# A change to a kernel

A Trainium2 kernel in raw Bass. Each change is traced through the code before it is run; then its result is given, and at the end why.

## The inputs

From the reference program:

~~~python
D_MODEL = 1024
BATCH = 1
SEQ = 256
DEPTH = 2
CHUNK = 64
N_EVEN = (DEPTH + 1) // 2
N_ODD = DEPTH // 2
EPS = 1e-6
ROPE_THETA = 10000.0
GM_GROUPS = 4
GM_GROUP_DIM = 128
GM_WIDTH = GM_GROUPS * GM_GROUP_DIM
GM_BLOCK = 128
MLA_HEADS = 8
MLA_Q_RANK = 384
MLA_KV_RANK = 256
MLA_NOPE = 64
MLA_ROPE = 32
MLA_V = 64
MLA_QK = MLA_NOPE + MLA_ROPE
ATTN_BLOCK = 128
EVEN_IN = 2 * GM_WIDTH + MLA_Q_RANK + MLA_KV_RANK + MLA_ROPE
EVEN_MIX = GM_WIDTH + MLA_HEADS * MLA_V
RET_HEADS = 4
RET_QK = 256
RET_V = 512
ODD_IN = 2 * RET_HEADS * RET_QK + 2 * RET_HEADS * RET_V
ODD_MIX = RET_HEADS * RET_V
D_FF = -(-8 * D_MODEL // (3 * 256)) * 256
D_FF_2 = 4096
LN_EPS = 1e-5
NORM_EPS = 1e-6
H_A = 4
DK_A = 128
DV_A = 128
CONV_K = 4
A_QK = H_A * DK_A
A_V = H_A * DV_A
H_B = 4
D_B = 128
B_PREV = 8
REL_CLIP = 128
B_W = H_B * D_B
H_C = 8
HKV_C = 2
G_C = H_C // HKV_C
D_C = 64
WINDOW = 128
C_PREV = WINDOW // CHUNK
C_Q = H_C * D_C
C_KV = HKV_C * D_C
N_BRANCH = 3
D_IN = sum(IN_SPLITS)
def setup_inputs(seed=0):
    out = dict(first_inputs(seed))
    for name, value in second_inputs(seed + 1).items():
        if name != "x":
            out[name + "_2"] = value
    return out
def setup_inputs(seed=0):
    import zlib
    import numpy as np
    out = dict(_drawn_inputs(seed))
    spreads = {}
    factors = {'mla_q_a_norm': 4.038,
     'mla_kv_a_norm': 2.821,
     'mla_k_norm': 3.88,
     'b_in_2': 8.0,
     'a_log_2': 4.578,
     'gdn_norm_g_2': 43.766,
     'rel_bias_2': 29.594,
     'sinks_2': 186.88,
     'b_gate_2': 8.0,
     'dt_bias_2': 2.832,
     'w_br_c_2': 2.714}
    for name, (base, spread) in spreads.items():
        noise = np.random.default_rng([zlib.crc32(name.encode()), seed]).standard_normal(out[name].shape)
        drawn = base * np.exp(spread * noise) if base else spread * noise
        out[name] = jnp.asarray(drawn.astype(out[name].dtype))
    for name, factor in factors.items():
        out[name] = (out[name] * factor).astype(out[name].dtype)
    return out
~~~

## The kernel

This version passes the check below. Parts that the changes do not touch are left out, as marked.

~~~python
from contextlib import ExitStack
import concourse.bass as bass
from concourse import mybir
import numpy as np
F32 = mybir.dt.float32
F32R = mybir.dt.float32r
U8 = mybir.dt.uint8
ALU = mybir.AluOpType
ACT = mybir.ActivationFunctionType
AX = mybir.AxisListType.X
NRAW, NHL, CW = 6, 5, 1024
ALPHA = float(4.0 ** 0.25)
# ... lines 13 to 34 left out
NBLK = BLK * 128
# ... lines 36 to 67 left out
ORDER = weight_order()
# ... lines 69 to 82 left out
AT = {key: c for c, key in enumerate(ORDER)}
# ... lines 84 to 87 left out
        self.h, self.n, self.plan, self.at = h, 0, plan, {}
    def up(self, *key, by=1):
        self.n += by
        assert key not in self.at, key
        self.at[key] = self.n
        return by
# ... lines 94 to 98 left out
    def wait_ge(self, sig, *key):
        v = sig.of(*key)
        if self.seen.get(sig, 0) < v:
            self.seen[sig] = v
            self.e.wait_ge(sig.h, v)
# ... lines 104 to 143 left out
class Carve:
    def __init__(self, arena, size, at=0):
        self.arena, self.size, self.at = arena, size, at
    def get(self, *shape):
        n = int(np.prod(shape))
        v = self.arena[:, self.at:self.at + n]
        self.at += n
        assert self.at <= self.size, (self.at, self.size)
        if len(shape) == 2:
            v = v.rearrange("p (a b) -> p a b", b=shape[1])
        if len(shape) == 3:
            v = v.rearrange("p (a b c) -> p a b c", b=shape[1], c=shape[2])
        return v
def lay_memory(nc, ctx, plan):
# ... lines 158 to 166 left out
    at = -(-nc.sbuf_base // 64) * 64
    t12 = sb("t12", [128, 2048 + 128 + 16])
    m.t1, m.t2 = (t12[:, 1024 * i:1024 * i + 1024].rearrange("p (a b) -> p a b", b=256) for i in range(2))
    blk = nc.alloc_sbuf_tensor_at("blk", [128, NBLK + 128], F32R, offset=at, align_bytes=64)
# ... lines 171 to 173 left out
    m.pk = sb("pk", [128, NPACK])
    m.cst = sb("cst", [128, 768])
    m.lvm = sb("lvm", [128, 5, 128], U8)
    m.rowc = sb("rowc", [128, 704])
    m.epsc = sb("epsc", [128, 5])
# ... lines 179 to 183 left out
    nar = (left() if callable(left) else left) // 4 - 40 - 4096
    nar = min(nar, 21696)
    at = nc.sbuf_base
    at = -(-at // 64) * 64
    region = sb("region", [128, 4096 + nar + 16])
    m.H = nc.alloc_sbuf_tensor_at("H", [128, 32, 2, 256], F32R, offset=at, align_bytes=64)
    m.RX = nc.alloc_sbuf_tensor_at("RX", [128, 8, 2, 258], F32R, offset=at + 65536, align_bytes=64)
# ... lines 191 to 193 left out
    arena = region[:, 4112:]
    m.ps = [ctx.enter_context(nc.psum_tensor(f"ps{i}", [128, 512], F32)) for i in range(8)]
    m.ident, m.ones = m.cst[:, 0:128], m.cst[:, 128:256]
    m.Ucum, m.nSU, m.NEGU = m.cst[:, 256:384], m.cst[:, 384:512], m.cst[:, 512:640]
    m.own16 = m.cst[:, 640:768]
    m.sqs = [m.t1[:, 0:2, :], m.t1[:, 2:4, :], m.t2[:, 0:2, :], m.t2[:, 2:4, :]]
# ... lines 200 to 212 left out
    m.sq, m.rr, m.cs, m.mk, m.twk = c.get(5, 256), c.get(64), c.get(2, 32), c.get(384), c.get(4, 256)
    c = Carve(arena, nar)
    m.oRT, m.oqF, m.okF, m.ovT, m.sg = c.get(2), c.get(8, 256), c.get(8, 256), c.get(2, 2048), c.get(16, 256)
    m.cc, m.ss, m.dtr, m.oAT = c.get(2, 256), c.get(2, 256), c.get(4, 256), c.get(2, 384)
# ... lines 217 to 221 left out
    m.S, m.bb, m.pre, m.cv = c.get(4, 384), c.get(4, 384), c.get(4, 256), c.get(12, 256)
    m.kT, m.vT = c.get(8, 128), c.get(8, 128)
    m.lvf = m.vT[:, 0:5, :]
    m.negd, m.st, m.sm, m.nr, m.zf = c.get(384), c.get(5, 8), c.get(28, 8), c.get(2, 8), c.get(4, 256)
    m.DT, m.nLT, m.AT, m.kbg, m.T, m.TT = (c.get(8, 128) for _ in range(6))
# ... lines 227 to 233 left out
    m.sg4 = m.cv[:, 4:8, :]
    wide = [v.rearrange("p (a b) c -> p a (b c)", b=2) for v in (m.AT, m.kbg)]
    m.pr = [v[:, i, :] for v in (m.pre, wide[0], wide[1]) for i in range(4)]
# ... lines 237 to 247 stand in the diff
SIGNALS = [
    "set",
    "whi",
    "wlo",
    "gemm",
    "trx",
# ... lines 254 to 302 left out
    "dps",
    "dact",
    "ddve",
# ... lines 306 to 314 stand in the diff
    s = m.sig
    ps = m.ps
    side = Sides()
# ... lines 318 to 320 left out
    def take(b, *readers):
        for sig, *key in free[b]:
            w.wait_ge(s[sig], *key)
        free[b] = list(readers)
        return ps[b]
    def mm(out, lhsT, rhs, start=True, stop=True):
        return e.matmul(out, lhsT, rhs, start=start, stop=stop, skip_group_check=True)
    def mm3(out, wh, wl, ah, al, start, stop):
        mm(out, wh, ah, start=start, stop=False)
        mm(out, wl, ah, start=False, stop=False)
        return mm(out, wh, al, start=False, stop=stop)
# ... lines 332 to 339 left out
    def weights(name, i):
        c = used[0]
        used[0] += 1
        assert ORDER[c] == (name, i), (c, ORDER[c], name, i)
        w.wait_ge(s["wlo"], c)
        return m.whi[:, c % NHL, :], m.wlo[:, c % NHL, :]
    def gemm_fm(name, i, out, ah, al, st=None):
        wh, wl = weights(name, i)
# ... lines 348 to 353 left out
    def gemm_wide(name, i, b):
        wh, wl = weights(name, i)
# ... lines 356 to 359 left out
    def gemm_first(st, specs, wide=False, a=m.xx):
        wv = []
        for k in range(8):
            w.wait_ge(s["xlo"], st, k)
            for n, (name, i, out) in enumerate(specs):
                if k == 0:
                    wv.append(weights(name, i))
                wh, wl = wv[n]
# ... lines 368 to 374 left out
    def gemm_tm(name, i0, outs, ah, al, K, kper, n, after=None, st=None):
        one = len(outs) == 1
        for c in range(K // kper):
            wh, wl = weights(name, i0 + c)
            for kk in range(kper):
# ... lines 380 to 382 left out
                for tt in range(2):
                    o = outs[0][:, n * tt:n * tt + n] if one else outs[tt][:, 0:n]
                    sl = slice(tt * 128, tt * 128 + 128)
# ... lines 386 to 391 left out
    def gemm_acc(name, i, ah, al, k, first, readers, half=None):
        wh, wl = weights(name, i)
# ... lines 394 to 402 left out
    def gemm_last(name, i, tag, hb):
        for p in range(4):
            wh, wl = weights(name, i + p)
# ... lines 406 to 412 left out
    def rms_stats(st, RT=False, last=1, bank=7):
# ... lines 414 to 420 left out
        if RT:
            b = take(6, ("root", st, "T"))
            for tt in range(2):
                sl = slice(tt * 128, tt * 128 + 128)
# ... lines 425 to 431 left out
    def layer_norm(st):
        w.wait_ge(s["ysum"], st, 6)
        b = take(6, ("msq", st), ("mean", st))
        mm(b[:, 0:256], m.onm, m.R[:, 0, :], start=True, stop=False)
        w.wait_ge(s["sqsum"], st, 6)
        b2 = take(7, ("var", st))
        mm(b2[:, 0:256], m.onm, m.t8[0], start=True, stop=False)
        w.wait_ge(s["xadd"], st, 7)
        mm(b[:, 0:256], m.onm, m.x[:, 7, :], start=False, stop=True).then_inc(s["stat"].h, s["stat"].up(st, "mean"))
        w.wait_ge(s["xsq"], st, 7)
        mm(b2[:, 0:256], m.onm, m.t8[7], start=False, stop=True).then_inc(s["stat"].h, s["stat"].up(st))
    def gemm_raw(st, spec, at):
# ... lines 444 to 447 left out
        def tile(n, k):
            wh, wl, b = parts[n]
            c = k * 128
            a = m.RX[:, k]
            return mm3(b[:, 0:258], wh[:, c:c + 128], wl[:, c:c + 128], a[:, 0, :], a[:, 1, :], k == 0, k == 7)
        keys, parts = [], []
        w.wait_ge(s["rgl"], st)
        for n in range(4):
# ... lines 456 to 459 left out
            if n == at:
                layer_norm(st)
        w.wait_ge(s["rxl"], st, 7)
        for n in range(4):
            tile(n, 7).then_inc(s["gemm"].h, s["gemm"].up(*keys[n]))
        for n in range(4, 6):
            begin(n)
# ... lines 467 to 472 stand in the diff
                return take(2 * j + g, ("rawm", st, j, g))
            if single(kind, j):
                return take(first_bank(kind, j) + g, ("fmul", st, j) if g else ("silu", st, j))
            return take(first_bank(kind, j) + g, ("fsum", st, j, g))
        if kind == "ln":
            gemm_raw(st, lambda n: (wu if n % 2 else wg, n // 2, bank(n // 2, n % 2)), at)
        else:
            gemm_first(st, [(wu if g else wg, j, bank(j, g)) for j in range(2) for g in range(2)], wide=True)
        if kind == "rms":
            rms_stats(st, bank=3)
        for j in range(3 if kind == "ln" else 2, nt):
            if single(kind, j):
                gemm_fm(wg, j, bank(j, 0)[:, 0:256], xh, xl, st)
                gemm_fm(wu, j, bank(j, 1)[:, 0:256], xh, xl)
# ... lines 487 to 492 stand in the diff
            for k in range(nt):
                if k % 8 == 0:
                    wh, wl = weights(wd, n * down_chunks(nt) + k // 8)
                w.wait_ge(s["hlo"], st, k)
                c = k % 8 * 128
                t = mm2(b, wh[:, c:c + 128], wl[:, c:c + 128], m.H[:, k], k == 0)
                if k % 8 == 7 or k == nt - 1:
                    t.then_inc(s["gemm"].h, s["gemm"].up(wd, n * down_chunks(nt) + k // 8))
            if ln and n == 2:
                centre(then, 4)
# ... lines 503 to 510 left out
    def attend(tag, nh, qf, kf, vf, S, PT, bks, put, ready, go, vready=()):
# ... lines 512 to 543 left out
    def even():
# ... lines 545 to 550 left out
        wh, wl = weights("ew_pe", 0)
# ... lines 552 to 558 left out
        def value(c):
            wh, wl = weights("ew_v", c)
            for kk in range(2):
                k, cols = 2 * c + kk, slice(kk * 512, kk * 512 + 512)
                for tt in range(2):
                    sl = slice(tt * 128, tt * 128 + 128)
# ... lines 565 to 571 left out
        for tt in range(2):
# ... lines 573 to 703 left out
    def hybrid(l):
# ... lines 705 to 852 left out
        def value(hf, banks):
            bv = [take(b, ("pdve", l, "v", hf, tt))[:, 0:VW] for tt, b in enumerate(banks)]
            for k in range(8):
                c0 = k % 3 * VW
                if k % 3 == 0:
                    wh, wl = weights(f"mw_v{l}", 3 * hf + k // 3)
                for tt in range(2):
                    sl = slice(tt * 128, tt * 128 + 128)
# ... lines 861 to 881 left out
        def product(br, p, b, oh, tag, till):
            side.until(lambda: till in flag)
            wh, wl = weights(f"mw_br{l}", br * 4 + p)
            for i in range(2):
                o = b[:, i * 256:i * 256 + 256]
                for k in range(4):
                    w.wait_ge(s["hlo"], tag, l, k // 2 if tag == "b" else k)
# ... lines 889 to 901 left out
        st = f"t{l}"
# ... lines 903 to 910 left out
    for p in range(4):
        b = take(p, ("xadd", "in", p))
        for kk in range(2):
            for tt in range(2):
                t = e.transpose(b[:, kk * 256 + tt * 128:kk * 256 + tt * 128 + 128],
                                m.xtm[:, tt, (2 * p + kk) * 128:(2 * p + kk + 1) * 128], m.ident)
        t.then_inc(s["trx"].h, s["trx"].up("in", p))
    even()
    ffn("f0", "fg0", "fu0", "fd0", 22, "rms", "o", False)
    odd()
    ffn("f1", "fg1", "fu1", "fd1", 22, "rms", "s00", False)
    for l in range(2):
# ... lines 923 to 936 stand in the diff
    ps = m.ps
    side = Sides()
    done = [0, 0]
    x, xh, h1, h2, R = m.x, m.xh, m.h1, m.h2, m.R
    def pk(name, i=0, n=1):
        return m.pk[:, OFF[name] + i:OFF[name] + i + n]
# ... lines 943 to 946 left out
    def upper(c):
# ... lines 948 to 951 left out
        e.activation(m.whi[:, c % NHL, 0:cw], m.raw[:, c % NRAW, 0:cw], ACT.Copy).then_inc(s["whi"].h, s["whi"].up(c))
    def chunk(n=1):
        while done[1] < min(done[0] + NHL, len(ORDER)):
            upper(done[1])
            done[1] += 1
        done[0] += n
    def prefetch(fn):
        e.activation(m.junk, m.epsc[:, 0:1], fn)
# ... lines 960 to 964 left out
    def upper_x(st, gname, k):
        g = {} if gname is None else {"scale": pk(gname, k)}
        e.activation(xh[:, k, :], x[:, k, :], ACT.Copy, **g).then_inc(s["xhi"].h, s["xhi"].up(st, k))
    def rms_parts(st, gname, xin):
# ... lines 969 to 975 left out
        for p in range(4):
            e.activation(m.sqs[p], x[:, 2 * p:2 * p + 2, :], ACT.Square).then_inc(s["xsq"].h, s["xsq"].up(st, p))
    def rms_tile(st, gname, n):
        w.wait_ge(s["xadd"], st, n)
        upper_x(st, gname, n)
        if gname is not None:
            e.activation(m.t8[n], x[:, n, :], ACT.Square).then_inc(s["xsq"].h, s["xsq"].up(st, n))
    def rms_stats(st, RT=False, nxt=None, bank=7):
        w.wait_ge(s["stat"], st)
        w.wait_ge(s["acc"], st)
        e.activation(m.t8[2], ps[bank][:, 0:256], ACT.Sqrt, bias=m.epsc[:, 0:1]).then_inc(
            s["root"].h, s["root"].up(st))
        if RT:
            w.wait_ge(s["stat"], st, "T")
            e.activation(m.epsc[:, 2:4], ps[6][:, 0:2], ACT.Sqrt, bias=m.epsc[:, 0:1]).then_inc(
                s["root"].h, s["root"].up(st, "T"))
        if nxt is not None:
            prefetch(nxt)
    def norm_tile(st, names, n, nz, bank):
# ... lines 995 to 1009 stand in the diff
                square(k)
# ... lines 1011 to 1018 stand in the diff
        e.activation(m.t8[1], ps[6][:, 0:256], ACT.Square).then_inc(s["msq"].h, s["msq"].up(st))
        w.wait_ge(s["var"], st)
        e.activation(m.t8[3], m.t8[2], ACT.Sqrt, bias=m.epsc[:, 1:2]).then_inc(s["root"].h, s["root"].up(st))
# ... lines 1022 to 1034 stand in the diff
        e.activation(v, v, ACT.Identity, bias=pk(bname, k)).then_inc(s["xfull"].h, s["xfull"].up(st, k))
    def ffn(st, wg, wu, wd, nt, kind, tile, bname=None):
        def raw(j):
            return kind == "ln" and j < 3
        def hidden(j):
            w.wait_ge(s["fmul"], st, j)
            e.activation(m.H[:, j, 0, :], m.t2[:, j % 4, :], ACT.Copy, scale=-0.5 if raw(j) else 1.0).then_inc(
# ... lines 1042 to 1055 left out
        for j in range(nt):
# ... lines 1057 to 1061 left out
            if raw(j):
# ... lines 1063 to 1065 left out
                e.activation(g, g, ACT.Silu, scale=-1.0, bias=m.wgb[:, 2 * j, 1:2]).then_inc(
# ... lines 1067 to 1069 left out
                e.activation(g, ps[first_bank(kind, j)][:, 0:256], ACT.Silu).then_inc(s["silu"].h, s["silu"].up(st, j))
            else:
                w.wait_ge(s["fpre"] if kind == "rms" else s["fsum"], st, j, 0)
# ... lines 1073 to 1078 stand in the diff
                chunk()
            if n == 0:
                w.wait_ge(s["hlo"], st, nt - 1)
# ... lines 1082 to 1090 left out
    def attend(tag, nh, S, PT, st, bks, sink, put, go):
        for h0 in range(0, nh, 4):
# ... lines 1093 to 1097 left out
            for i in range(4):
                if i == 2:
                    yield from go(h0, "e1")
                for g, sl in ((0, slice(0, 128)), (1, slice(128, 384))):
                    c = g * 4 + i
                    e.activation(S[:, i, sl], S[:, i, sl], ACT.Exp, bias=st[:, 1, c:c + 1],
                                 accum_out=st[:, 2, c:c + 1]).then_inc(s["aact"].h, s["aact"].up("e", tag, h0 + i, g))
            for i in range(4):
# ... lines 1106 to 1108 left out
                e.activation(PT[:, i, :], ps[bks[i % 2]][:, 0:384], ACT.Copy).then_inc(
# ... lines 1110 to 1114 left out
    def even():
# ... lines 1116 to 1141 left out
        def ukv(half):
            chunk()
            for tt in range(2):
                w.wait_ge(s["gemm"], "ew_ukv", half)
                w.wait_ge(s["rstd"], "rr")
                e.activation(m.kvT[:, tt, half * 512:half * 512 + 512], ps[tt][:, :], ACT.Copy,
                             scale=m.rr[:, 6 + tt:7 + tt]).then_inc(s["eact"].h, s["eact"].up("kv", half, tt))
        def uq(half):
            for _ in range(3):
                chunk()
            for tt in range(2):
                i0 = half * 16 + tt * 8
                w.wait_ge(s["gemm"], "ew_uq", 3 * half + 2)
                e.activation(m.qkT[:, i0:i0 + 4, :].rearrange("p a b -> p (a b)"), ps[2 + tt][:, 0:384], ACT.Copy,
                             scale=m.rr[:, 4 + tt:5 + tt]).then_inc(s["eact"].h, s["eact"].up("q", half, tt))
# ... lines 1157 to 1164 left out
        def heads(half):
# ... lines 1166 to 1175 left out
            e.activation(m.sqt[:, 1536 + half * 16:1552 + half * 16], m.rr[:, 8 + half * 16:24 + half * 16], ACT.Sqrt,
                         bias=m.epsc[:, 0:1], scale=1.0 / 96).then_inc(s["root"].h, s["root"].up("h", half))
# ... lines 1178 to 1288 left out
    def hybrid(l):
# ... lines 1290 to 1363 left out
        def delta():
            pe4 = [4, 5, 6, 7]
            for n in range(2):
                yield from side.at(5 + n)
                w.wait_ge(s["dps"], l, "kT", n)
                for h in range(4):
                    i = 4 * n + h
                    e.activation(m.DT[:, i, :], ps[6 + n][:, h * 128:h * 128 + 128], ACT.Square,
                                 accum_out=m.SK[:, 0, i:i + 1]).then_inc(s["dact"].h, s["dact"].up(l, "sk", i))
# ... lines 1373 to 1468 left out
        def gates(br, p, b, dst):
# ... lines 1470 to 1473 left out
            for i in range(2):
                t = e.activation(dst[:, i, :], ps[b][:, i * 256:i * 256 + 256], ACT.Sigmoid,
                                 bias=pk(f"bg{l}", br * 8 + 2 * p + i))
# ... lines 1477 to 1491 left out
        old = None
        for br, till in ((1, "B"), (0, "A")):
            for p in range(4):
                if old:
                    w.wait_ge(s["merge"], l, *old, 1)
                gates(br, p, 0, R)
                old = br, p
# ... lines 1499 to 1519 left out
    prefetch(ACT.Sqrt)
    odd()
    rms_parts("f1", "nf1", ("f1",))
    ffn("f1", "fg1", "fu1", "fd1", 22, "rms", lambda n: rms_tile("s00", None, n))
    for l in range(2):
        names = f"l1g{l}", f"l1b{l}"
        ffn(f"s0{l}", f"sg0{l}", f"su0{l}", f"sd0{l}", 32, "ln" if l else "plain",
            lambda n: norm_tile(f"m{l}", names, n, 3, 4), "l3b0")
# ... lines 1528 to 1540 stand in the diff
    ps = m.ps
    side = Sides()
    done, behind = [0, 0], [0]
    x, xh, xl, h1, h2, R = m.x, m.xh, m.xl, m.h1, m.h2, m.R
    def pk(name, i=0, n=1):
        return m.pk[:, OFF[name] + i:OFF[name] + i + n]
    def row(n):
        return m.rowc[:, ROW[n][0]:ROW[n][0] + ROW[n][1]]
# ... lines 1549 to 1554 left out
    def lower(c):
        cw = width(*ORDER[c])
        w.wait_ge(s["whi"], c)
        e.tensor_tensor(m.wlo[:, c % NHL, 0:cw], m.raw[:, c % NRAW, 0:cw], m.whi[:, c % NHL, 0:cw].bitcast(F32),
                        ALU.subtract).then_inc(s["wlo"].h, s["wlo"].up(c))
    def chunk(n=1):
        while done[1] < min(done[0] + NHL - behind[0], len(ORDER)):
            lower(done[1])
            done[1] += 1
        done[0] += n
    def take_in(p):
        w.wait_ge(s["trx"], "in", p)
        e.tensor_copy(x[:, 2 * p:2 * p + 2, :], two(p)).then_inc(s["xadd"].h, s["xadd"].up("in", p))
    def add_pair(st, p, alpha, gemm):
        v = x[:, 2 * p:2 * p + 2, :]
        w.wait_ge(s["gemm"], gemm[0], gemm[1] + p)
        e.scalar_tensor_tensor(v, v, alpha, two(p), ALU.mult, ALU.add).then_inc(s["xadd"].h, s["xadd"].up(st, p))
    def low(dst, src, hi, sig, *key):
        w.wait_ge(s[sig[0]], *key)
        e.tensor_tensor(dst, src, hi.bitcast(F32), ALU.subtract).then_inc(s[sig[1]].h, s[sig[1]].up(*key))
    def produce(n, ahead=0):
        for _ in range(n):
            if done[1] < min(done[0] + NHL + ahead, len(ORDER)):
# ... lines 1578 to 1584 stand in the diff
        residual(st)
        v, b = x[:, n, :], ps[bank]
        w.wait_ge(s["gemm"], *gemm)
        e.scalar_tensor_tensor(v, v, alpha, b[:, 0:256], ALU.mult, ALU.add).then_inc(
# ... lines 1589 to 1591 left out
    def add_one(st, n, alpha, gemm, bank):
# ... lines 1593 to 1595 left out
        e.scalar_tensor_tensor(v, v, alpha, ps[bank][:, 0:256], ALU.mult, ALU.add).then_inc(
            s["xadd"].h, s["xadd"].up(st, n))
    def lower_x(st, gname, k):
        if gname is None:
            low(xl[:, k, :], x[:, k, :], xh[:, k, :], ("xhi", "xlo"), st, k)
        else:
            w.wait_ge(s["xhi"], st, k)
            e.scalar_tensor_tensor(xl[:, k, :], x[:, k, :], pk(gname, k), xh[:, k, :].bitcast(F32),
                                   ALU.mult, ALU.subtract).then_inc(s["xlo"].h, s["xlo"].up(st, k))
    def rms_parts(st, gname, gemm):
# ... lines 1606 to 1616 left out
        e.tensor_tensor(acc, m.sqs[0], m.sqs[1], ALU.add).then_inc(s["acc"].h, s["acc"].up(st, 0))
        w.wait_ge(s["xsq"], st, 2)
        w.wait_ge(s["acc"], st, 0)
        e.tensor_tensor(acc, acc, m.sqs[2], ALU.add).then_inc(s["acc"].h, s["acc"].up(st, 1))
        w.wait_ge(s["xsq"], st, 3)
        w.wait_ge(s["acc"], st, 1)
        e.tensor_tensor(acc, acc, m.sqs[3], ALU.add).then_inc(s["acc"].h, s["acc"].up(st))
# ... lines 1624 to 1626 left out
        if gname is None or n in (0, 7):
# ... lines 1628 to 1633 left out
    def rms_stats(st, RT=None):
        w.wait_ge(s["root"], st)
        e.reciprocal(R[:, 0, :], m.t8[2]).then_inc(s["rstd"].h, s["rstd"].up(st))
        if RT is not None:
# ... lines 1638 to 1644 stand in the diff
            w.wait_ge(s["ycen"], st, n)
        if n == 7 and not late:
            squares(st, 6)
        add(st, n, ALPHA if n < nz else 1.0, gemm, bank)
        if n == 1:
# ... lines 1650 to 1661 stand in the diff
                v = x[:, k, :]
                e.tensor_tensor(v, v, m.t8[7], ALU.subtract).then_inc(s["ycen"].h, s["ycen"].up(st, k))
            for k in range(nz, 8):
                v = x[:, k, :]
                e.scalar_tensor_tensor(v, v, ALPHA, m.t8[7], ALU.mult, ALU.subtract).then_inc(
                    s["ycen"].h, s["ycen"].up(st, k))
                if k - nz + 1 < nz and not late:
                    total(st, k - nz + 1, nz)
            for k in range(1, 1 if late else nz):
                squares(st, k)
        elif nz <= n < 7 and not late:
            if n > nz:
                squares(st, n - 1)
            total(st, n, nz)
        elif n == 7:
            if late:
# ... lines 1678 to 1685 stand in the diff
            w.wait_ge(s["ysum"], st, k - 1)
        e.tensor_tensor(R[:, 0, :], x[:, 0, :] if k == 1 else R[:, 0, :], x[:, k, :], ALU.add).then_inc(
            s["ysum"].h, s["ysum"].up(st, k))
# ... lines 1689 to 1693 left out
    def raw_low(st, names, k):
        w.wait_ge(s["rxh"], st, k)
        e.scalar_tensor_tensor(m.RX[:, k, 1, 0:256], x[:, k, :], pk(names[0], k), m.RX[:, k, 0, 0:256].bitcast(F32),
                               ALU.mult, ALU.subtract).then_inc(s["rxl"].h, s["rxl"].up(st, k))
    def layer_norm(st, names):
        def centre(p):
            v = x[:, 2 * p:2 * p + 2, :]
            w.wait_ge(s["xsq"], st, 2 * p + 1)
            e.tensor_tensor(v, v, R[:, 0:1, :].broadcast_to([128, 2, 256]), ALU.subtract).then_inc(
                s["cen"].h, s["cen"].up(st, p))
        w.wait_ge(s["stat"], st)
        w.wait_ge(s["msq"], st)
        e.tensor_tensor(m.t8[2], ps[7][:, 0:256], m.t8[1], ALU.subtract).then_inc(s["var"].h, s["var"].up(st))
        w.wait_ge(s["mean"], st)
        centre(0)
        w.wait_ge(s["root"], st)
# ... lines 1710 to 1717 stand in the diff
                w.wait_ge(s["cen"], st, k // 2)
                e.scalar_tensor_tensor(x[:, k, :], x[:, k, :], pk(names[0], k), R[:, 1, :], ALU.mult, ALU.mult).then_inc(
# ... lines 1720 to 1727 stand in the diff
                e.scalar_tensor_tensor(xl[:, v, :], x[:, v, :], pk(names[1], v), xh[:, v, :].bitcast(F32), ALU.add,
                                       ALU.subtract).then_inc(s["xlo"].h, s["xlo"].up(st, v))
# ... lines 1730 to 1735 stand in the diff
        if bias is None:
            t = e.tensor_copy(m.wgb[:, i, 1:2], b[:, 257:258])
        else:
            t = e.tensor_tensor(m.wgb[:, i, 1:2], b[:, 257:258], bias, ALU.add)
        t.then_inc(s["wgb"].h, s["wgb"].up(*key[1]))
        w.wait_ge(s["wgb"], *key[1])
        e.scalar_tensor_tensor(dst, R[:, 0, :], m.wgb[:, i, 0:1], b[:, 0:256], ALU.mult, ALU.subtract).then_inc(
# ... lines 1743 to 1745 left out
    def ffn(st, wg, wu, wd, nt, kind, half, tile):
        rms = kind == "rms"
        def hidden(j):
            G, U = m.t1[:, j % 4, :], m.t2[:, j % 4, :]
            b = ps[first_bank(kind, j) + 1]
            if kind == "ln" and j < 3:
# ... lines 1752 to 1754 left out
                e.scalar_tensor_tensor(U, U, m.wgb[:, 2 * j + 1, 1:2], G, ALU.subtract, ALU.mult).then_inc(
# ... lines 1756 to 1821 left out
    def attend(tag, nh, bias, S, st, bks, put, scale, go, sink=None, slope=None):
# ... lines 1823 to 2403 left out
    e.memset(m.epsc[:, 0:1], 1e-6).then_inc(s["set"].h, s["set"].up("e6"))
    e.memset(m.epsc[:, 1:2], 1e-5).then_inc(s["set"].h, s["set"].up("e5"))
    e.memset(m.epsc[:, 4:5], 128 * 1e-6 * 1e-6).then_inc(s["set"].h, s["set"].up("e12"))
# ... lines 2407 to 2413 left out
    ffn("f0", "fg0", "fu0", "fd0", 22, "rms", 1.0, lambda n, gemm: rms_tile("o", "nm1", n, gemm))
    odd()
    rms_parts("f1", "nf1", ("ow_out", 12))
    ffn("f1", "fg1", "fu1", "fd1", 22, "rms", 1.0, lambda n, gemm: rms_tile("s00", None, n, gemm))
    for l in range(2):
        st, names = f"m{l}", (f"l1g{l}", f"l1b{l}")
        ffn(f"s0{l}", f"sg0{l}", f"su0{l}", f"sd0{l}", 32, "ln" if l else "plain", 0.5,
            lambda n, gemm: norm_tile(st, names, n, 3, add_wide, gemm, n % 4))
# ... lines 2422 to 2434 stand in the diff
    def pk(name, i=0, n=1):
        return m.pk[:, OFF[name] + i:OFF[name] + i + n]
    def norm(st, nt):
        for j in range(nt):
            g = m.t1[:, j % 4, :]
# ... lines 2440 to 2442 left out
    def hybrid(l):
# ... lines 2444 to 2450 left out
        def then(t, *key):
# ... lines 2452 to 2456 left out
        e.dma_start(m.E, ins["blk"]).then_inc(s["blk"].h, s["blk"].up(l, by=16))
        W0, W1, W2, W3 = (f8(v) for v in (m.W0, m.W1, m.W2, m.W3))
        w.wait_ge(s["pdve"], l, "v", 0, 1)
        w.wait_ge(s["rowc"], l)
# ... lines 2461 to 2475 left out
        w.wait_ge(s["blk"], l)
# ... lines 2477 to 2483 left out
def sync_program(e, m, ins, out):
# ... lines 2485 to 2487 left out
    def load(sig, key, dst, src):
        e.dma_start(dst, src).then_inc(s[sig].h, s[sig].up(key, by=16))
    def col(n):
        return c_[:, COFF[n]:COFF[n] + dict(CONSTS)[n]]
    def constants(c):
# ... lines 2493 to 2497 left out
        if c == AT["ow_v", 0] + 10:
# ... lines 2499 to 2501 left out
            load("dtr", "in", m.dtr, col("dtr").rearrange("p (a b) -> p a b", b=256))
        for l in range(2):
            if c == AT[f"mw_a{l}", 0] + 10:
                w.wait_ge(s["gemm"], f"mw_a{l}", 5)
                load("rowc", l, m.rowc[:, 0:ROWC], ins[f"rowc{l}"].partition_broadcast(128))
                load("negd", l, m.negd, col("negd"))
            if c == AT[f"mw_a{l}", 0] + 17:
# ... lines 2509 to 2514 stand in the diff
    for c, (name, i) in enumerate(ORDER):
        constants(c)
        if c >= NRAW:
# ... lines 2518 to 2528 stand in the diff
        m = lay_memory(nc, ctx, plan)
        block = ctx.enter_context(nc.Block())
        @block.sync
        def _(e):
            sync_program(e, m, ins, out)
# ... lines 2534 to 2551 left out
def tm(w, kper, n):
    K, N = w.shape
    return w.reshape(K // (kper * 128), kper, 128, N // n, n).transpose(3, 0, 2, 1, 4).reshape(-1, 128, kper * n)
def cols(v):
    return v.reshape(-1, 128).T
def lay_out(a):
# ... lines 2558 to 2565 left out
    def out(w):
        last = w[-512:].reshape(4, 128, 4, 2, 128).transpose(2, 1, 3, 0, 4).reshape(4, 128, 1024)
# ... lines 2568 to 2579 left out
    pk = [cols(a["norm_mix"][0]), cols(a["norm_mix"][1]), cols(a["norm_ffn"][0]), cols(a["norm_ffn"][1]),
          cols(a["gm_v_norm"][0]), cols(a["mla_q_a_norm"][0]), cols(a["mla_kv_a_norm"][0]), cols(a["ret_out_norm"][0])]
# ... lines 2582 to 2584 left out
    for l in range(2):
# ... lines 2586 to 2611 left out
        d[f"relb{l}"] = np.concatenate([rb[:, :, 128:], rb], 2).transpose(1, 0, 2)
        pk += [cols(a[n][l]) for n in ("ln1_g_2", "ln1_b_2", "ln2_g_2", "ln2_b_2", "ln3_g_2", "ln3_b_2")]
        pk += [cols(b[0:1536]), cols(b[1544:2056]), cols(b[2056:2568]), cols(b[2568:3080]), cols(b[3592:4104][qperm]),
               cols(b[4104:4232]), cols(a["b_gate_2"][l]), cols(a["conv_w_2"][l]), cols(a["gdn_norm_g_2"][l])]
# ... lines 2616 to 2621 stand in the diff
    f = np.float32
    i = np.arange(128)
    c = {"ident": np.eye(128), "ones": np.ones((128, 128)), "U": i[:, None] <= i[None, :],
# ... lines 2625 to 2638 left out
    dd = np.arange(256)[None, None, :] - i[:, None, None]
# ... lines 2640 to 2654 left out
def kernel(**inputs):
# ... lines 2656 to 2662 left out
    def build(plan):
        nc = _bacc.Bacc("TRN2", target_bir_lowering=False, num_devices=1)
        ins = {k[3:]: nc.dram_tensor(k, v.shape, _mybir.dt.from_np(v.dtype), kind="ExternalInput").ap()
# ... lines 2666 to 2671 left out
~~~

## The check

Each version is built for the chip and then run in the instruction-level simulator with its race detector on. The run must end, and the outputs must be finite and agree with the reference within bounds. A version can fail by a data race, a semaphore race, a deadlock, NaN or inf, wrong values, a read of memory that it has not written, or a refusal by the build. The simulator fills memory that was never written with NaN and refuses most reads of bytes that still belong to an earlier tile.

## Change 1, to the kernel above

~~~diff
--- before.py
+++ after.py
@@ -237,11 +237,14 @@
     m.mo_bank = [2, 3, 4, 5, 0, 1, 6, 7]
     m.bq8 = m.rowc[:, ROWC:ROWC + 4]
     m.mgs = m.sqs
-    m.otm = arena[:, 0:2048].rearrange("p (a b) -> p a b", b=1024)
+    c = Carve(arena, nar, at=16432)
+    m.lng, m.lnb, m.aI = c.get(2, 512), c.get(2, 512), c.get(128)
+    m.tst = c.get(12, 2)
+    m.otm = m.x.rearrange("p a b -> p (a b)").rearrange("p (t h c) -> p t h c", t=2, h=2)
     def sig(name):
         return Sig(ctx.enter_context(nc.semaphore(f"s_{name}")), plan and plan[name])
     names = ["x", "cst", "pk", "lvm", "out"] + [f"raw{i}" for i in range(NRAW)]
-    names += ["rowa", "gmw", "cs", "mk", "cc", "ss", "dtr", "rowc", "relb", "negd", "blk"]
+    names += ["rowa", "gmw", "cs", "mk", "cc", "ss", "dtr", "rowc", "relb", "negd", "blk", "rowe"]
     names += SIGNALS
     m.sig = {n: sig(n) for n in names}
     return m
@@ -306,9 +309,13 @@
     "dpool",
     "gate",
     "merge",
-    "fin",
-    "ocpa",
-    "ocpd",
+    "alpha",
+    "tok",
+    "tsum",
+    "tsq",
+    "tdev",
+    "trt",
+    "tout",
 ]
 def tensor_program(e, m):
     w = Waits(e)
@@ -467,6 +474,37 @@
             for k in range(8):
                 t = tile(n, k)
             t.then_inc(s["gemm"].h, s["gemm"].up(*keys[n]))
+    def down_tokens(st, wd):
+        def tile(c, tt, wh, wl):
+            b = bt[tt]
+            for kk in range(2):
+                k, cols, sl = c % 16 * 2 + kk, slice(kk * 512, kk * 512 + 512), slice(tt * 128, tt * 128 + 128)
+                w.wait_ge(s["hlo"], st, k)
+                mm(b[:, :], m.H[:, k, 0, sl], wh[:, cols], start=False, stop=False)
+                mm(b[:, :], m.H[:, k, 1, sl], wh[:, cols], start=False, stop=False)
+                t = mm(b[:, :], m.H[:, k, 0, sl], wl[:, cols], start=False, stop=k == 31)
+            return t
+        w.wait_ge(s["xfull"], st, 7)
+        w.wait_ge(s["alpha"], "in")
+        for hf in range(2):
+            bt = [take(2 * hf + tt) for tt in range(2)]
+            for tt in range(2):
+                for k in range(4):
+                    mm(bt[tt][:, k * 128:k * 128 + 128], m.x[:, 4 * hf + k, tt * 128:tt * 128 + 128], m.aI,
+                       start=k == 0, stop=False)
+            last = 16 if hf == 0 else 12
+            for c in range(last):
+                wv = weights(wd, 16 * hf + c)
+                for tt in range(2):
+                    t = tile(c, tt, *wv)
+                t.then_inc(s["gemm"].h, s["gemm"].up(wd, 16 * hf + c))
+        wv = []
+        for c in range(12, 16):
+            wv.append(weights(wd, 16 + c))
+            t = tile(c, 0, *wv[-1])
+        t.then_inc(s["tok"].h, s["tok"].up(0))
+        for c in range(12, 16):
+            tile(c, 1, *wv[c - 12]).then_inc(s["gemm"].h, s["gemm"].up(wd, 16 + c))
     def ffn(st, wg, wu, wd, nt, kind, then, ln, at=0):
         def bank(j, g):
             if kind == "ln" and j < 3:
@@ -487,6 +525,8 @@
             else:
                 gemm_wide(wg, j, bank(j, 0))
                 gemm_wide(wu, j, bank(j, 1))
+        if then == "end":
+            return down_tokens(st, wd)
         b0 = 0 if nt == 32 else 4
         for n in range(8):
             b = take(b0 + n % 4, ("xadd", then, n))
@@ -923,14 +963,6 @@
         ffn(f"s0{l}", f"sg0{l}", f"su0{l}", f"sd0{l}", 32, "ln" if l else "plain", f"m{l}", True)
         hybrid(l)
         ffn(f"t{l}", f"sg1{l}", f"su1{l}", f"sd1{l}", 32, "ln", "s01" if l == 0 else "end", True, at=1)
-    layer_norm("end")
-    for hf in range(2):
-        w.wait_ge(s["fin"], 4 * hf + 3)
-        for tt in range(2):
-            b = take(4 + tt * 2 + hf)
-            for k in range(4):
-                t = e.transpose(b[:, k * 128:k * 128 + 128], m.x[:, hf * 4 + k, tt * 128:tt * 128 + 128], m.ident)
-            t.then_inc(s["trx"].h, s["trx"].up("out", hf, tt))
 def scalar_program(e, m):
     w = Waits(e)
     s = m.sig
@@ -995,15 +1027,13 @@
         def square(k):
             w.wait_ge(s["ycen"] if k < nz else s["xadd"], st, k)
             e.activation(m.t8[k], x[:, k, :], ACT.Square).then_inc(s["xsq"].h, s["xsq"].up(st, k))
-            if st != "end":
-                e.activation(m.RX[:, k, 0, 0:256], x[:, k, :], ACT.Copy, scale=pk(names[0], k)).then_inc(
-                    s["rxh"].h, s["rxh"].up(st, k))
+            e.activation(m.RX[:, k, 0, 0:256], x[:, k, :], ACT.Copy, scale=pk(names[0], k)).then_inc(
+                s["rxh"].h, s["rxh"].up(st, k))
         if n == nz - 1:
             prefetch(ACT.Sqrt)
-            if st != "end":
-                e.activation(m.RX[:, :, 0, 256], pk(names[0], 0, 8), ACT.Copy).then_inc(
-                    s["rgh"].h, s["rgh"].up(st, 0))
-                e.activation(m.RX[:, :, 0, 257], pk(names[1], 0, 8), ACT.Copy).then_inc(s["rgh"].h, s["rgh"].up(st))
+            e.activation(m.RX[:, :, 0, 256], pk(names[0], 0, 8), ACT.Copy).then_inc(
+                s["rgh"].h, s["rgh"].up(st, 0))
+            e.activation(m.RX[:, :, 0, 257], pk(names[1], 0, 8), ACT.Copy).then_inc(s["rgh"].h, s["rgh"].up(st))
             w.wait_ge(s["stat"], st, "c")
             e.activation(m.t8[7], ps[bank][:, 0:256], ACT.Copy, scale=4.0).then_inc(s["ctr"].h, s["ctr"].up(st))
             for k in range(nz):
@@ -1011,8 +1041,7 @@
         elif n >= nz:
             square(n)
     def layer_norm(st, names):
-        if st != "end":
-            chunk(4)
+        chunk(4)
         w.wait_ge(s["sqsum"], st, 6)
         w.wait_ge(s["stat"], st, "mean")
         e.activation(R[:, 0, :], ps[6][:, 0:256], ACT.Copy).then_inc(s["mean"].h, s["mean"].up(st))
@@ -1022,13 +1051,31 @@
         for k in range(8):
             v = x[:, k, :]
             w.wait_ge(s["xnrm"], st, k)
-            if st == "end":
-                e.activation(v, v, ACT.Identity, bias=pk(names[1], k)).then_inc(s["fin"].h, s["fin"].up(k))
-                continue
             e.activation(xh[:, k, :], v, ACT.Identity, bias=pk(names[1], k)).then_inc(s["xhi"].h, s["xhi"].up(st, k))
             if k in (2, 5, 7):
                 produce(1)
         done[0] += 2
+    def token_tile(n):
+        if n == 0:
+            prefetch(ACT.Sqrt)
+        if n == 5:
+            for tt in range(2):
+                w.wait_ge(s["tsum"], "c")
+                e.activation(m.sqs[tt].rearrange("p a b -> p (a b)"),
+                             ps[tt][:, :], ACT.Square, bias=m.tst[:, 1, tt:tt + 1],
+                             accum_out=m.tst[:, 3, tt:tt + 1]).then_inc(s["tsq"].h, s["tsq"].up(0, tt))
+    def token_norm(wd):
+        for tt in range(2):
+            if tt == 0:
+                w.wait_ge(s["tok"], 0)
+            else:
+                w.wait_ge(s["gemm"], wd, 31)
+            e.activation(m.sqs[2 + tt].rearrange("p a b -> p (a b)"), ps[2 + tt][:, :], ACT.Square,
+                         bias=m.tst[:, 1, tt:tt + 1], accum_out=m.tst[:, 4, tt:tt + 1]).then_inc(
+                s["tsq"].h, s["tsq"].up(1, tt))
+            w.wait_ge(s["tdev"], "v", tt)
+            e.activation(m.tst[:, 10, tt:tt + 1], m.tst[:, 9, tt:tt + 1], ACT.Sqrt, bias=m.epsc[:, 1:2]).then_inc(
+                s["trt"].h, s["trt"].up(tt))
     def full(st, bname, k):
         v = x[:, k, :]
         w.wait_ge(s["xlo"], st, k)
@@ -1073,6 +1120,8 @@
                 e.activation(g, g, ACT.Silu).then_inc(s["silu"].h, s["silu"].up(st, j))
             if kind == "ln" and 12 <= j < 20:
                 full(st, bname, j - 12)
+            if st == "t1" and j == 20:
+                e.activation(m.aI, m.ident, ACT.Copy, scale=ALPHA).then_inc(s["alpha"].h, s["alpha"].up("in"))
         hidden(nt - 1)
         for n in range(8):
             for _ in range(down_chunks(nt)):
@@ -1528,13 +1577,12 @@
         layer_norm(f"m{l}", names)
         hybrid(l)
         layer_norm(f"t{l}", (f"l2g{l}", f"l2b{l}"))
-        st, names = "s01" if l == 0 else "end", (f"l3g{l}", f"l3b{l}")
-        ffn(f"t{l}", f"sg1{l}", f"su1{l}", f"sd1{l}", 32, "ln", lambda n: norm_tile(st, names, n, 3, 4), f"l2b{l}")
-        layer_norm(st, names)
-    for hf in range(2):
-        w.wait_ge(s["trx"], "out", hf, 1)
-        e.activation(m.otm[:, 1, hf * 512:hf * 512 + 512], ps[6 + hf][:, :], ACT.Copy).then_inc(
-            s["ocpa"].h, s["ocpa"].up(hf))
+        names = f"l3g{l}", f"l3b{l}"
+        ffn(f"t{l}", f"sg1{l}", f"su1{l}", f"sd1{l}", 32, "ln",
+            token_tile if l else lambda n: norm_tile("s01", names, n, 3, 4), f"l2b{l}")
+        if l == 0:
+            layer_norm("s01", names)
+    token_norm("sd11")
 def vector_program(e, m):
     w = Waits(e)
     s = m.sig
@@ -1578,7 +1626,7 @@
                 lower(done[1])
                 done[1] += 1
     def residual(st):
-        old = {"t0": "m0", "s01": "t0", "m1": "s01", "t1": "m1", "end": "t1"}.get(st)
+        old = {"t0": "m0", "s01": "t0", "m1": "s01", "t1": "m1"}.get(st)
         if old:
             w.wait_ge(s["xfull"], old, 7)
     def add_wide(st, n, alpha, gemm, bank):
@@ -1638,7 +1686,7 @@
             w.wait_ge(s["root"], st, "T")
             e.reciprocal(RT, m.epsc[:, 2:4]).then_inc(s["rstd"].h, s["rstd"].up(st, "T"))
     def norm_tile(st, names, n, nz, add, gemm, bank, late=False):
-        if st != "end" and n >= nz:
+        if n >= nz:
             for k in range(nz) if n == nz else (n - 1,):
                 raw_low(st, names, k)
         if n >= nz:
@@ -1650,12 +1698,11 @@
             w.wait_ge(s["xadd"], st, 1)
             e.tensor_tensor(m.t8[6], x[:, 0, :], x[:, 1, :], ALU.add).then_inc(s["acc"].h, s["acc"].up(st, "c"))
         if n == nz - 1:
-            if st != "end":
-                w.wait_ge(s["rgh"], st)
-                for c in range(2):
-                    t = e.tensor_tensor(m.RX[:, :, 1, 256 + c], pk(names[c], 0, 8), m.RX[:, :, 0, 256 + c].bitcast(F32),
-                                        ALU.subtract)
-                t.then_inc(s["rgl"].h, s["rgl"].up(st))
+            w.wait_ge(s["rgh"], st)
+            for c in range(2):
+                t = e.tensor_tensor(m.RX[:, :, 1, 256 + c], pk(names[c], 0, 8), m.RX[:, :, 0, 256 + c].bitcast(F32),
+                                    ALU.subtract)
+            t.then_inc(s["rgl"].h, s["rgl"].up(st))
             w.wait_ge(s["ctr"], st)
             w.wait_ge(s["xadd"], st, n)
             for k in range(nz):
@@ -1678,8 +1725,7 @@
                 for k in range(1, 7):
                     total(st, k, nz)
                     squares(st, k)
-            if st != "end":
-                raw_low(st, names, 7)
+            raw_low(st, names, 7)
     def total(st, k, nz):
         w.wait_ge(s["ycen"] if k < nz else s["xadd"], st, k)
         if k > 1:
@@ -1710,8 +1756,7 @@
         e.reciprocal(R[:, 1, :], m.t8[3]).then_inc(s["rstd"].h, s["rstd"].up(st))
         centre(1)
         centre(2)
-        if st != "end":
-            chunk(4)
+        chunk(4)
         for k in range(9):
             if k < 8:
                 w.wait_ge(s["rstd"], st)
@@ -1720,8 +1765,6 @@
                     s["xnrm"].h, s["xnrm"].up(st, k))
             if k == 3:
                 centre(3)
-            if st == "end":
-                continue
             if k:
                 v = k - 1
                 w.wait_ge(s["xhi"], st, v)
@@ -1730,6 +1773,49 @@
             if k in (3, 6, 8):
                 produce(1)
         done[0] += 2
+    def token_tile(n, gemm):
+        st = m.tst
+        if n == 4:
+            w.wait_ge(s["gemm"], gemm[0], 15)
+            for tt in range(2):
+                e.tensor_reduce(st[:, 0, tt:tt + 1], ps[tt][:, :], AX, ALU.add).then_inc(s["tsum"].h, s["tsum"].up(0, tt))
+            w.wait_ge(s["tsum"], 0, 1)
+            e.tensor_scalar(st[:, 1, :], st[:, 0, :], -1.0 / 512, None, ALU.mult).then_inc(s["tsum"].h, s["tsum"].up("c"))
+            e.tensor_scalar(st[:, 2, :], st[:, 0, :], 1.0 / 1024, None, ALU.mult).then_inc(s["tsum"].h, s["tsum"].up("m"))
+        if n == 6:
+            w.wait_ge(s["tsq"], 0, 1)
+            e.tensor_scalar(st[:, 5, :], st[:, 3, :], 1.0 / 1024, None, ALU.mult).then_inc(s["tsum"].h, s["tsum"].up("q"))
+    def token_norm(wd):
+        w.wait_ge(s["rowe"], "lnb")
+        for tt in range(2):
+            v = [m.tst[:, i, tt:tt + 1] for i in range(12)]
+            if tt == 0:
+                w.wait_ge(s["tok"], 0)
+            else:
+                w.wait_ge(s["gemm"], wd, 31)
+            e.tensor_reduce(v[6], ps[2 + tt][:, :], AX, ALU.add).then_inc(s["tsum"].h, s["tsum"].up(1, tt))
+            w.wait_ge(s["tsum"], 1, tt)
+            e.scalar_tensor_tensor(v[7], v[6], 1.0 / 1024, v[2], ALU.mult, ALU.subtract).then_inc(
+                s["tdev"].h, s["tdev"].up("d", tt))
+            w.wait_ge(s["tdev"], "d", tt)
+            e.tensor_tensor(v[8], v[7], v[7], ALU.mult).then_inc(s["tdev"].h, s["tdev"].up("dd", tt))
+            e.tensor_tensor(v[11], v[7], v[1], ALU.subtract).then_inc(s["tdev"].h, s["tdev"].up("mu", tt))
+            w.wait_ge(s["tdev"], "dd", tt)
+            e.tensor_tensor(v[8], v[5], v[8], ALU.subtract).then_inc(s["tdev"].h, s["tdev"].up("w", tt))
+            w.wait_ge(s["tdev"], "w", tt)
+            w.wait_ge(s["tsq"], 1, tt)
+            e.scalar_tensor_tensor(v[9], v[4], 1.0 / 1024, v[8], ALU.mult, ALU.add).then_inc(
+                s["tdev"].h, s["tdev"].up("v", tt))
+            for hf in range(2):
+                e.scalar_tensor_tensor(m.otm[:, tt, hf, :], ps[2 * hf + tt][:, :], v[11], m.lng[:, hf, :], ALU.subtract,
+                                       ALU.mult).then_inc(s["tdev"].h, s["tdev"].up("z", tt, hf))
+            w.wait_ge(s["trt"], tt)
+            e.reciprocal(v[6], v[10]).then_inc(s["tdev"].h, s["tdev"].up("r", tt))
+            w.wait_ge(s["tdev"], "r", tt)
+            for hf in range(2):
+                o = m.otm[:, tt, hf, :]
+                e.scalar_tensor_tensor(o, o, v[6], m.lnb[:, hf, :], ALU.mult, ALU.add).then_inc(
+                    s["tout"].h, s["tout"].up(tt, hf))
     def raw(dst, b, i, key, bias=None):
         w.wait_ge(s["gemm"], *key[0])
         e.tensor_copy(m.wgb[:, i, 0:1], b[:, 256:257])
@@ -2422,13 +2508,12 @@
         layer_norm(st, names)
         hybrid(l)
         layer_norm(f"t{l}", (f"l2g{l}", f"l2b{l}"))
-        st, names = "s01" if l == 0 else "end", (f"l3g{l}", f"l3b{l}")
+        st, names = "s01", (f"l3g{l}", f"l3b{l}")
         ffn(f"t{l}", f"sg1{l}", f"su1{l}", f"sd1{l}", 32, "ln", 0.5,
-            lambda n, gemm: norm_tile(st, names, n, 3, add_wide, gemm, n % 4))
-        layer_norm(st, names)
-    for hf in range(2):
-        w.wait_ge(s["trx"], "out", hf, 0)
-        e.tensor_copy(m.otm[:, 0, hf * 512:hf * 512 + 512], ps[4 + hf][:, :]).then_inc(s["ocpd"].h, s["ocpd"].up(hf))
+            token_tile if l else lambda n, gemm: norm_tile(st, names, n, 3, add_wide, gemm, n % 4))
+        if l == 0:
+            layer_norm(st, names)
+    token_norm("sd11")
 def gpsimd_program(e, m, ins):
     w = Waits(e)
     s = m.sig
@@ -2509,6 +2594,10 @@
                 load("relb", l, m.bb, ins[f"relb{l}"])
                 if l == 0:
                     load("lvm", "in", m.lvf, ins["lvmask"])
+        if c == AT["sg11", 16]:
+            w.wait_ge(s["gemm"], "sg11", 3)
+            load("rowe", "in", m.lng.rearrange("p a b -> p (a b)"), ins["rowe"][0].partition_broadcast(128))
+            load("rowe", "lnb", m.lnb.rearrange("p a b -> p (a b)"), ins["rowe"][1].partition_broadcast(128))
     load("x", "in", m.xtm, ins["x"].rearrange("(a p) d -> p a d", p=128))
     load("cst", "in", m.cst[:, :], c_[:, 0:768])
     load("pk", "in", m.pk[:, :], ins["pack"])
@@ -2518,11 +2607,10 @@
             w.wait_ge(s["wlo"], c - NRAW)
         r = c % NRAW
         e.dma_start(m.raw[:, r, 0:width(name, i)], chunk_of(ins, name, i)).then_inc(s[f"raw{r}"].h, s[f"raw{r}"].up(c, by=16))
-    for hf in range(2):
-        for tt, done in enumerate(("ocpd", "ocpa")):
-            w.wait_ge(s[done], hf)
-            load("out", (hf, tt), out[tt * 128:tt * 128 + 128, hf * 512:hf * 512 + 512],
-                 m.otm[:, tt, hf * 512:hf * 512 + 512])
+    for tt in range(2):
+        for hf in range(2):
+            w.wait_ge(s["tout"], tt, hf)
+            load("out", (tt, hf), out[tt * 128:tt * 128 + 128, hf * 512:hf * 512 + 512], m.otm[:, tt, hf, :])
     w.wait_ge(s["out"], (1, 1))
 def emit(nc, ins, out, plan):
     with ExitStack() as ctx:
@@ -2616,6 +2704,9 @@
     d["pack"] = np.concatenate(pk, 1)
     d["rowa"] = np.concatenate([a["mla_q_norm"][0], a["mla_k_norm"][0], a["gm_b_s"][0].reshape(-1)])
     d["gmw"] = a["gm_w_s"][0]
+    v = tm(a["w_ff2_out_2"][1], 2, 512).reshape(8, 4, 128, 1024)
+    d["sd11"] = v.transpose(0, 2, 1, 3).reshape(8, 128, 4096)
+    d["rowe"] = np.stack([a["ln3_g_2"][1], a["ln3_b_2"][1]])
     d["x"] = a["x"][0]
     return d
 def constants():
~~~

### Trace

1. The diff, in order.
   - lay_memory: `lng`, `lnb`, `aI`, `tst` are carved from arena float 16432; `otm` becomes a view of `m.x`; semaphore `rowe` is added.
   - SIGNALS: `fin`, `ocpa`, `ocpd` go; seven names come.
   - TensorE: `down_tokens` uses banks 0 to 3 and signals `gemm` and `tok`; the final layer norm and transposes go.
   - ScalarE: the `"end"` branches go; `token_tile`, `token_norm` and the write of `aI` at j == 20 come.
   - VectorE: the `"end"` branches go; `token_tile` and `token_norm` come.
   - Sync: two `rowe` loads and a new output loop.
   - Host: `sd11` is re-laid and `rowe` is new.

2. Does the new carve overlap a live buffer? H holds 32*2*256 = 16384 floats from the region start, and RX holds 8*2*258 = 4128, ending at float 20512. The arena starts at 4112, so RX ends at arena float 16400, below 16432. The new items take 1024 + 1024 + 128 + 24 = 2200 floats and end at 18632, under the cap of 21696. The total for `nar` is not printed. Earlier hybrid buffers may lie there; the sync load waits on `gemm` `"sg11", 3`, and `aI` is written at j == 20, both after the hybrid layer has fed the t1 FFN. The hybrid's own last readers are left out.

3. Does `sd11` match its consumer? `tm(w, 2, 512)` gives index n*16 + c, with 2 row tiles of 512 columns. Chunk `16 * hf + c` therefore holds hidden tiles k = 2c and 2c+1 for column half hf, as `k = c % 16 * 2 + kk` reads them. The packing to 8 x 128 x 4096 puts four chunks side by side; `chunk_of` is left out. Consumption runs 0..15, 16..27, 28..31, so the order assertion in `weights` sees a rising sequence.

4. Can holding four chunks stall the weight ring? The tail keeps 28 to 31 while NHL is 5. By slot count, chunk 31 reuses the slot of 26, whose `gemm` is signalled in the preceding loop. Chunk 28's second use raises `gemm` later, but no later chunk needs its slot. This closes.

5. Are the PSUM groups sound? For hf = 0, bank 0: k = 0 has `start=True`, and k = 1, 2, 3 write columns 128, 256 and 384 with `start=False`. The Trainium skill's PSUM page says the first flag clears bits over the whole 2 KiB bank, so these three overwrite and set their bits; the later 512-column products then add. The value is x transposed times `aI`, hence ALPHA*x, plus H-hi*W-hi + H-lo*W-hi + H-hi*W-lo. The old code applied ALPHA to the same residual. `take` covers the earlier readers of banks 0 to 3; `xfull` 7 and `alpha` cover the inputs.

6. Do the cross-engine waits form a cycle? VectorE at n = 4 waits for `gemm` (`sd11`, 15), only earlier chunks. ScalarE at n = 5 waits for `tsum` `"c"`, issued by VectorE at n = 4. VectorE at n = 6 waits for `tsq` (0, 1) from ScalarE at n = 5. VectorE may first need whi 31, made in ScalarE's n = 6 chunks, but those follow ScalarE's n = 5, which depends only on VectorE's n = 4. No cycle appears, although the exact position of the tile call is left out.

7. Semaphore counts. `tsum` goes (0,0)=1, (0,1)=2, c=3, m=4, q=5, (1,0)=6, (1,1)=7, all on VectorE. `tdev` for tt = 0 goes d=1, dd=2, mu=3, w=4, v=5, z=6 and 7, r=8. Waiting for w covers `v[11]`, waiting for r covers the in-place `o`, and (1, tt) covers the older mean and q. The `rowe` loads give 16 and 32, and VectorE waits for 32, the full total, so neither partial completion can stand in for the other.

8. Is the algebra right? `v[1]` = -S1/512 = -c. `v[7]` = S2/1024 - S1/1024, which is mean - c. `v[11]` = `v[7]` - `v[1]` = mean. The variance is Q1/1024 - d² + Q2/1024 with Q taken about c, which is exact. ScalarE adds 1e-5 from `epsc[:, 1:2]`, VectorE takes the reciprocal, and gain and bias are along the free dimension. The `otm` order t, h, c matches the output slices.

9. Does `otm` overwrite x early? Its first write follows `tok` 0. The hf = 1 reads of x precede that increment on TensorE, and the skill's TensorE page says matmuls complete in program order. ScalarE's last x write is covered by `xfull` into TensorE. The output DMA waits for `tout` per half. This closes.

10. Do the scratch writes collide? `sqs[0]` and `sqs[1]` lie in `t1`. ScalarE writes them after `tsum` c, which sits behind VectorE's FFN work. `sqs[2]` and `sqs[3]` lie in `t2`, written after `tok` or `gemm` 31, after every `hlo` has been waited for. `accum_out` targets are written before they are read, under `tsq`.

11. Can two engines meet in one bank? Banks 0 and 1: VectorE reduces first, ScalarE squares after `"c"`, and VectorE's z comes after `tsq` (1, tt); ordered. Bank 2: after `tok` 0, VectorE's `tensor_reduce(v[6], ps[2 + tt]...)` and ScalarE's `Square` both read it, and nothing orders these two. Bank 3 has the same pair after `gemm` 31. TensorE writes bank 3 while bank 2 is read; separate banks. The skill's PSUM page counts concurrent reads by two engines as a collision on silicon. Both accesses are reads, so no data ordering is broken; whether the detector reports reads against reads is not shown in the printed lines. This stays open as the main risk.

12. Remaining legality. Each VectorE instruction has at most one PSUM input, the z operation pairing PSUM with `lng` in SBUF. No narrow PSUM write is added. Removing the `"end"` calls takes their `trx`, `fin` and `ocpa`/`ocpd` producers and waiters together. The lambda for l = 0 still sees `"s01"` and its own names. `m.x.rearrange` needs `m.x` contiguous; its declaration is left out, but its use as 8 by 256 fits.

13. Weighing: values, counts, weight order and buffer lifetimes all close on printed lines. The riskiest new write is `otm` over x, closed by `w.wait_ge(s["tok"], 0)`. The unordered pair of reads in banks 2 and 3 would surface as a bank conflict if reads are counted; as memory accesses they do not race. The forecast is a pass, with B the likeliest failure.

Verdict before the run: it passes the check (chance of passing: 70 in 100).

### Result

The version failed with a data race.

~~~text
PsumBankConflict: PSUM bank conflict (core 0): Activation READ(ps2) and the earlier DVE READ(ps2) both use PSUM bank 2, partitions 0-31, and nothing orders them: the earlier instruction is DVE instruction #2647 and engine Activation is only synchronized with DVE instructions through #2645.
Prior Instruction I-11295 : DVE TensorReduce wait:S[s_tok]>=1 out=[dt.float32@region_set+22732:[[25804, 128], [1, 1]]] in=[dt.float32@ps2_set:[[512, 128], [1, 512]]] op=AluOpType.add axis=AxisListType.X  update:S[s_tsum]++1
Current Instruction I-5819 : ACT Activation wait:S[s_tok]>=1 out=[dt.float32@t12_set+1024:[[2192, 128], [1, 512]], dt.float32@region_set+22728:[[25804, 128], [1, 1]]] in=[dt.float32@ps2_set:[[512, 128], [1, 512]], dt.float32@region_set+22722:[[25804, 128], [1, 1]], 1, 0] func=ActivationFunctionType.Square  update:S[s_tsq]++1
~~~

## Trying a fix

Step 11 found this fault. DVE #2647 is the `tensor_reduce` of `ps[2]`; Activation I-5819 is the `Square`, synchronized only through #2645. `Square` must also wait for `tsum` (1, tt), which mends bank 3 too and lets VectorE's reduce go first.

~~~diff
--- before.py
+++ after.py
@@ -1071,4 +1071,5 @@
             else:
                 w.wait_ge(s["gemm"], wd, 31)
+            w.wait_ge(s["tsum"], 1, tt)
             e.activation(m.sqs[2 + tt].rearrange("p a b -> p (a b)"), ps[2 + tt][:, :], ACT.Square,
                          bias=m.tst[:, 1, tt:tt + 1], accum_out=m.tst[:, 4, tt:tt + 1]).then_inc(
~~~

ScalarE now reads bank 2 after `tsum` 6 and bank 3 after `tsum` 7, and VectorE's later reads already wait for `tsq`. No cycle arises: reduce 0 needs only `tok`, and reduce 1 needs `trt` 0, which ScalarE issues before its second wait. No signal count or space total changes. The remaining risk is a fault in the output tail or in the values, which the stopped run had not reached. Chance of passing: 88 in 100.

The patched version passed the check.

The pass confirms that ordering ScalarE's `Square` behind VectorE's reduce closes the conflict on banks 2 and 3; the patched version was not run on a chip. The patch cures the fault and keeps the whole change, giving up only `Square`'s freedom to go first. "must also wait" is too strong: a wait on `tsq` (1, tt) before VectorE's `tensor_reduce` would also order the pair. "reduce 0 needs only `tok`" is false: `w.wait_ge(s["rowe"], "lnb")` comes before it.

## Why change 1 failed

The deciding rule is the one the message applies: two engines that use one PSUM bank in the same 32-partition quadrant with nothing to order them conflict, even when both read. The PSUM page cited in step 11 states it too. Before the change the output copies kept the engines apart, with ScalarE on `ps[6 + hf]` and VectorE on `ps[4 + hf]`.

A chip could be harmed: the same page measures ScalarE-read with VectorE-read on one bank and quadrant raising `PSUM_COLLISION`, mostly with wrong data, when the accesses overlap.

The trace in hindsight. Step 11 found the exact pair and cited the page that counts concurrent reads as a collision. It then played the pair down with "Both accesses are reads, so no data ordering is broken" and left it open whether the detector reports reads. The misjudgement was to let data ordering outweigh the rule of the page it had just cited. Step 13 repeated that weighing with "as memory accesses they do not race" and forecast a pass. Its claim that weight order and buffer lifetimes "all close on printed lines" is also false: step 2 left out the hybrid's last readers and step 3 left out `chunk_of`.

The code also shows the contrast inside the same change. On banks 0 and 1 ScalarE waits for `tsum` `"c"` before squaring, whereas on banks 2 and 3 it waited only for `tok` or `gemm`. The patched version gives the second pair the same kind of wait and passes.

The arena offsets in step 2 agree with the message (22732 - 4112 = 18620, row 6 of `tst`), and the semaphore counts in step 7 and the variance algebra in step 8 hold on recounting.

To carry over. When a change makes ScalarE and VectorE both read one PSUM bank in the same 32-partition quadrant, find the wait that orders one engine after the other; a shared wait on TensorE does not, and two reads count as a conflict.
